# A change to a kernel

A Trainium2 kernel in raw Bass. Each change is traced through the code before it is run; then its result is given, and at the end why.

## The inputs

From the reference program:

~~~python
D_MODEL = 1024
BATCH = 1
SEQ = 128
DEPTH = 2
DEC_BATCH = 1
DEC_SEQ = 256
PAST_LEN = 128
GRID_W = 64
N_EVEN = (DEPTH + 1) // 2
N_ODD = DEPTH // 2
D_A = D_MODEL // 2
D_B = D_MODEL - D_A
A_HEADS = 4
A_DK = D_A // A_HEADS
A_DV = D_A // A_HEADS
B_HEADS = 8
B_DH = D_B // B_HEADS
NA_ROWS = 8
NA_COLS = 16
CHUNK = 32
Q_BLOCK = 128
CONV_W = 3
D_FF = ((8 * D_MODEL // 3 + 127) // 128) * 128
N_MOD = 9
AB_IN = 5 * D_A + 3 * D_B
EPS = 1e-6
LB_MAX = 1.0 - 1e-4
kernel_name = "hybrid_hgrn2_natten_shortconv_diffusion_step"
_drawn_inputs = setup_inputs
def setup_inputs(seed: int = 0) -> dict:
    key = jax.random.key(seed)
    ks = jax.random.split(key, 24)
    D = D_MODEL
    def nrm(k, shape, s):
        return jax.random.normal(k, shape, jnp.float32) * s
    return {
        'x_prompt': nrm(ks[0], (BATCH, SEQ, D), 1.0),
        'x_sample': nrm(ks[1], (DEC_BATCH, DEC_SEQ, D), 1.0),
        'c': nrm(ks[2], (DEC_BATCH, D), 1.0),
        'state_hgrn': nrm(ks[3], (DEC_BATCH, N_EVEN, 2, A_HEADS, A_DK, A_DV), 0.5),
        'cache_k': nrm(ks[4], (DEC_BATCH, N_EVEN, B_HEADS, PAST_LEN, B_DH), 1.0),
        'cache_v': nrm(ks[5], (DEC_BATCH, N_EVEN, B_HEADS, PAST_LEN, B_DH), 1.0),
        'c_ctx': nrm(ks[6], (D,), 1.0),
        'mod_w': nrm(ks[7], (DEPTH, D, N_MOD * D), D ** -0.5),
        'mod_b': nrm(ks[8], (DEPTH, N_MOD * D), 0.02),
        'norm_pre': 1.0 + nrm(ks[9], (DEPTH, 3, D), 0.02),
        'norm_post': 1.0 + nrm(ks[10], (DEPTH, 3, D), 0.02),
        'ffn_w_in': nrm(ks[11], (DEPTH, 2, D, 2 * D_FF), D ** -0.5),
        'ffn_w_out': nrm(ks[12], (DEPTH, 2, D_FF, D), D_FF ** -0.5),
        'ab_w_in': nrm(ks[13], (N_EVEN, D, AB_IN), D ** -0.5),
        'ab_w_out': nrm(ks[14], (N_EVEN, D_A + D_B, D), (D_A + D_B) ** -0.5),
        'a_lb': nrm(ks[15], (N_EVEN, 2, D_A), 1.0),
        'a_gnorm': 1.0 + nrm(ks[16], (N_EVEN, A_DV), 0.02),
        'b_rpb': nrm(ks[17], (N_EVEN, B_HEADS, 2 * NA_ROWS - 1, 2 * NA_COLS - 1), 0.1),
        'cv_w_in': nrm(ks[18], (N_ODD, D, 3 * D), D ** -0.5),
        'cv_conv': nrm(ks[19], (N_ODD, CONV_W, D), CONV_W ** -0.5),
        'cv_w_out': nrm(ks[20], (N_ODD, D, D), D ** -0.5),
    }
def setup_inputs(seed=0):
    import zlib
    import numpy as np
    out = dict(_drawn_inputs(seed))
    spreads = {}
    factors = {'norm_post': 2.95, 'a_gnorm': 4.979, 'b_rpb': 5.025}
    for name, (base, spread) in spreads.items():
        noise = np.random.default_rng([zlib.crc32(name.encode()), seed]).standard_normal(out[name].shape)
        drawn = base * np.exp(spread * noise) if base else spread * noise
        out[name] = __import__('jax').numpy.asarray(drawn.astype(out[name].dtype))
    for name, factor in factors.items():
        out[name] = (out[name] * factor).astype(out[name].dtype)
    return out
~~~

## The kernel

This version passes the check below. Parts that the changes do not touch are left out, as marked.

~~~python
from contextlib import ExitStack
import numpy as np
import concourse.bass as bass
from concourse import mybir
P = 128
D_MODEL, SEQ, DEC_SEQ, DEPTH = 1024, 128, 256, 2
NT = SEQ + DEC_SEQ
GROUPS = ((0, SEQ), (SEQ, NT))
KD = D_MODEL // P
D_FF = 2816
KF = D_FF // P
D_A = D_MODEL // 2
# ... lines 13 to 16 left out
TOKS = NT // P
UNITS = HEADS_A * TOKS
EPS = 1e-6
LB_MAX = 1.0 - 1e-4
# ... lines 21 to 26 stand in the diff
I32 = mybir.dt.int32
ALU = mybir.AluOpType
# ... lines 29 to 32 left out
SUBLAYERS = (("ffn", 0), ("even", 0), ("ffn", 1), ("ffn", 2), ("odd", 0), ("ffn", 3))
HALF = (0.5, 1.0, 0.5, 0.5, 1.0, 0.5)
BETWEEN = ("modB", "modD", "modE", "modH", "modJ")
MOD_GROUPS = {"mod0": 2, "modA": 1, "modK": 1, "modL": 1, "modB": 1, "modC": 6, "modD": 1, "modE": 1, "modG": 1,
              "modH": 1, "modI": 1, "modJ": 1}
def first_group(st):
    names = list(MOD_GROUPS)
    return sum(MOD_GROUPS[n] for n in names[:names.index(st)])
OPEN_BANK = (7, 6, 4, 7)
MOD_BANK = [7, 6, 7, 3, 2, 6, 5, 2, 3, 2, 3, 2, 6, 6, 7, 6, 0, 6]
# ... lines 43 to 46 left out
def constants():
# ... lines 48 to 57 left out
    order = np.concatenate([np.arange(64)[::-1], 64 + np.arange(64)[::-1]])
    return np.eye(P, dtype=np.float32), masks, window[order]
def ring_order():
    def run(st, a, b):
        return [(st, n) for n in range(a, b)]
    order = run("mod0", 0, 2) + run("in0", 0, 2) + run("mod0", 2, 8) + run("in0", 2, 22)
    order += run("modA", 0, 4) + run("out0", 0, 5) + run("modK", 0, 4) + run("out0", 5, 9) + run("modL", 0, 4)
    order += run("out0", 9, 12)
    for s in range(1, 6):
        kind, middle = SUBLAYERS[s][0], {3: ("modG", 4), 4: ("modI", 4)}
        order += run(f"in{s}", 0, 2) + run(BETWEEN[s - 1], 0, 4)
        if kind == "even":
            order += run(f"in{s}", 2, 6) + run("modC", 0, 2) + run(f"in{s}", 6, 7) + run("modC", 2, 4)
            order += run(f"in{s}", 7, 9) + run("modC", 4, 8) + run(f"in{s}", 9, 10)
            for q in range(4):
                order += run("modC", 8 + 4 * q, 12 + 4 * q) + run(f"in{s}", 10 + q, 11 + q)
            order += run(f"in{s}", 14, 16)
        else:
            order += run(f"in{s}", 2, IN_SLOTS[kind])
# ... lines 77 to 87 stand in the diff
            freed.append(("mod", mod))
        else:
            split += 1
            freed.append(("split", split))
    for st in stages:
        stages[st]["n"] = sum(1 for at in place if at[0] == st)
    return stages, freed, place
def trunk(nc, x_prompt, x_sample, c, state_hgrn, cache_k, cache_v, c_ctx, mod_w, mod_b, norm_pre, norm_post,
# ... lines 96 to 98 left out
    stages, freed, place = plan()
    ctx = ExitStack()
    with ctx:
        def sb(name, shape, dt=F32):
            return ctx.enter_context(nc.sbuf_tensor(name, shape, dt))
        def sem(name):
            return ctx.enter_context(nc.semaphore(name))
        X = sb("X", [P, KD, NT])
        RAW = sb("RAW", [P, RING, 8, 256])
        WH = sb("WH", [P, 4, 8, P], F32R)
        WL = sb("WL", [P, 4, 8, P], F32R)
        TT = sb("TT", [P, 4, NT])
        SQ = sb("SQ", [P, 2, NT])
        with nc.sbuf_tensor("BELOW_KPL", [P, 512], F32):
            with nc.sbuf_tensor("KPL", [P, 4, P], F32R) as KPL:
                pass
        SUMS = sb("SUMS", [P, 3 * NT])
        ACC, ROOT, RSTD = (SUMS[:, i * NT:(i + 1) * NT] for i in range(3))
        IDENT = sb("IDENT", [P, P])
        ONES = sb("ONES", [P, P])
# ... lines 119 to 122 left out
        ROWS = sb("ROWS", [P, 256])
        MOD = sb("MOD", [P, 144, 2])
        CA = sb("CA", [P, 6, KD, 2])
        CC = sb("CC", [P, 6, KD, 2])
# ... lines 127 to 133 stand in the diff
        HH = sb("HH", [P, KD, NT], F32R)
        HL = sb("HL", [P, KD, NT], F32R)
        MIX_WORDS = 17152
        with nc.sbuf_tensor("AH", [P, KF, NT], F32R) as AH:
            with nc.sbuf_tensor("AL", [P, KF, NT], F32R) as AL:
                pass
        with ExitStack() as over_mix:
            def under(name, *shape):
                return over_mix.enter_context(nc.sbuf_tensor(name, [P, *shape], F32R))
            BQH, BKH = under("BQH", 4, NT), under("BKH", 4, NT)
            under("BELOW_KPH", 4 * NT + 384)
# ... lines 145 to 150 stand in the diff
            v = MIX[:, at:at + n]
            if len(shape) == 2:
# ... lines 153 to 165 left out
        QF, KFW, FF, FB, KBW, V, G = (mix(AT0 + i * W15, 4, NT) for i in range(7))
# ... lines 167 to 170 left out
        ST = mix(3 * W15 + 384, 8, P)
# ... lines 172 to 176 left out
        CB, CG = mix(0, KD, PADDED), mix(KD * PADDED, KD, PADDED)
        U = mix(2 * KD * PADDED, 2, PADDED)
# ... lines 179 to 183 left out
        bank = [ctx.enter_context(nc.psum_tensor(f"bank{i}", [P, 512], F32)) for i in range(8)]
# ... lines 185 to 189 left out
        half_ready = sem("half_ready")
        half_used = sem("half_used")
# ... lines 192 to 194 left out
        mod_cols = sem("mod_cols")
# ... lines 196 to 208 left out
        stat_done = sem("stat_done")
# ... lines 210 to 216 left out
        h_ready = sem("h_ready")
# ... lines 218 to 222 left out
        out_done = sem("out_done")
        out_sqy = sem("out_sqy")
        sq_added = sem("sq_added")
        y_added = sem("y_added")
        xy_done = sem("xy_done")
        xy_added = sem("xy_added")
# ... lines 229 to 237 left out
        cat_hi, cat_ready = sem("cat_hi"), sem("cat_ready")
# ... lines 239 to 246 left out
        pads_set, conv_step, conv_done = sem("pads_set"), sem("conv_step"), sem("conv_done")
# ... lines 248 to 266 left out
                return cols(ab_w_out[0], n * 256), 8
            return cols((cv_w_in if st.startswith("in") else cv_w_out)[0], n * 256), 8
# ... lines 269 to 284 stand in the diff
        def split_dve(e, st, jj, nk, i=0):
            out = []
            p, _ = ring_at(st, jj)
# ... lines 288 to 297 stand in the diff
            kind = SUBLAYERS[int(st[-1])][0]
            return min(8, KF - 8 * (n % 3)) if kind == "ffn" and st.startswith("out") else 8
        def ahead(e, split, s, part, n):
            st, n2 = f"{part}{s}", n + 2
            if n2 >= stages[st]["n"]:
                if part == "out" and s == 5 or part == "in" and SUBLAYERS[s][0] == "even":
                    return [lambda: None] * 2
                st, n2 = f"in{s + 1}" if part == "out" else f"out{s}", n2 - stages[st]["n"]
            return split(e, st, n2, out_nk(st, n2))
        def ffn_pairs(e, body, after_first):
            body(0, 0)
            after_first()
            with e.Fori(0, 3) as i:
# ... lines 311 to 356 stand in the diff
            return bank[tau % 4 if tau < 12 else tau % 2 if tau < 24 else 4 + tau % 4]
        def two_halves(t, other, at, blocks, b, left=0, right=None):
            a, z = t.rearrange("p h n -> p (h n)"), other.rearrange("p h n -> p (h n)")
# ... lines 360 to 372 left out
        def _(sp):
            def load(st, jj, src, nk, i=0):
                p, _ = ring_at(st, jj)
# ... lines 376 to 383 left out
            for st, n in ring_order():
# ... lines 385 to 388 left out
                elif n == 8:
                    f, m = SUBLAYERS[int(st[-1])][1], stages[st]["m"]
                    w = ffn_w_in[f // 2, f % 2].rearrange("(k p) n -> p k n", p=P)
                    with sp.Fori(0, 2) as i:
                        for j in range(8, 14):
                            sp.wait_ge(half_ready, i * 12 + 2 * (m + j - RING + 1))
# ... lines 395 to 397 left out
        def _(pool):
            pool.memset(ONES[:], 1.0)
            pool.memset(COND[:], 0.0)
            pool.memset(W7[:], 1.0)
            pool.memset(EPSC[:], EPS).then_inc(const_set, 1)
            def first_splits(st):
                pool.wait_ge(half_ready, 2 * stages[st]["m"])
# ... lines 405 to 417 stand in the diff
            pool.dma_start(CV, cache_v[0, 0].rearrange("h t d -> t h d")).then_inc(ctx_landed, 16)
# ... lines 419 to 427 left out
            for h in range(HEADS_B):
# ... lines 429 to 433 left out
                pool.tensor_tensor(BIAS[h % 2], rows, WINDOW[:].rearrange("p (a b) -> p a b", a=1)
                                   .broadcast_to([P, 6, GRID_W]), ALU.add).then_inc(bias_ready, 1)
                if h < HEADS_B - 2:
                    pool.wait_ge(bias_ready, h + 1)
# ... lines 438 to 445 stand in the diff
            rows = [(PAR_MOD, mod_b.rearrange("l (t p) -> (l t) p", p=P)),
# ... lines 447 to 454 left out
            for r0, src in rows:
                done, n = 0, src.shape[0]
                while done < n:
                    tile, at = divmod(r0 + done, P)
                    k = min(n - done, P - at)
                    act.dma_start(PS[at:at + k, tile, :], src[done:done + k, :]).then_inc(setup_landed, 16)
# ... lines 461 to 472 left out
            def mod_rows_out(g):
                B = bank[MOD_BANK[g]]
# ... lines 475 to 483 left out
            def root(src, at, when):
                act.wait_ge(*when)
                act.activation(STAT[:, at, :], src, ACT.Sqrt, bias=EPSC[:, 0:1],
                               scale=1.0 / D_MODEL).then_inc(root_done, 1)
# ... lines 488 to 519 left out
            def tile_squares(s, st, n, b, d):
                act.wait_ge(half_used, used(st, n, b))
                B = bank[4 + d % 4]
# ... lines 523 to 525 left out
                act.activation(o2, cols3(B), ACT.Square).then_inc(out_sq, 1)
# ... lines 527 to 530 left out
                if d >= 3:
                    act.wait_ge(y_added, 6 * s + d - 2)
# ... lines 533 to 535 left out
            def tile_scaled(s, OUT, d):
                for g, (t0, t1) in enumerate(GROUPS):
                    a = act.activation(OUT[:, d, t0:t1], bank[4 + d % 4][:, t0:t1], ACT.Copy,
                                       scale=CC[:, s, d, g:g + 1])
                a.then_inc(out_done, 1)
            def out_tile(s, OUT, st, n, b, d):
                tile_squares(s, st, n, b, d)
# ... lines 543 to 554 stand in the diff
                if s == 5:
                    return
                root(STAT[:, 4, :], 5, (sum_step, 5 * (s + 1)))
                high_parts(s + 1, 2)
                mod_rows_out(between(s + 1))
            def ffn(s):
                f, st = SUBLAYERS[s][1], f"in{s}"
                def pair(i, j):
                    nxt = [split_act(act, st, j + 2 + q, 8, i) for q in range(2)] if j < 20 else \
                        [split_act(act, f"out{s}", q, 8) for q in range(2)]
                    base = 22 * f + j
                    for b in range(2):
                        nxt[0][b]()
                        act.wait_ge(half_used, i * 12 + used(st, j, b))
                        act.wait_ge(gated, i * 6 + (base + b + 1))
                        act.activation(TT[:, b, :], cols3(bank[b]), ACT.Silu).then_inc(silu_done, 1)
# ... lines 571 to 800 left out
        def _(dve):
# ... lines 802 to 846 left out
            def full(s, d):
                dve.wait_ge(h_scaled, 8 * s + d + 1)
                if d >= 2:
                    dve.wait_ge(h_ready, 8 * s + d - 1)
# ... lines 851 to 854 left out
            def low(s, d):
                dve.wait_ge(h_full, 8 * s + d + 1)
                dve.wait_ge(h_hi, 8 * s + d + 1)
                dve.tensor_tensor(HL[:, d, :], TT[:, 2 + d % 2, :], HH[:, d, :].bitcast(F32),
                                  ALU.subtract).then_inc(h_ready, 1)
            def add_terms(s, d, OUT):
                if d == 0 and s == 5:
                    return
                if d == 0:
# ... lines 864 to 870 stand in the diff
                dve.tensor_tensor(ACC[:], ACC[:], SQ[:, d % 2, :], ALU.add).then_inc(sq_added, 1)
# ... lines 872 to 874 left out
                dve.wait_ge(y_added, 6 * s + d - 1)
                dve.tensor_tensor(RSTD[:], RSTD[:], TT[:, 2 + d % 2, :], ALU.add).then_inc(y_added, 1)
                dve.wait_ge(out_done, 4 + 8 * s + d + 1)
                dve.wait_ge(xy_added, 6 * s + d - 1)
                dve.tensor_tensor(TT[:, 0, :], X[:, d, :], OUT[:, d, :], ALU.mult).then_inc(xy_done, 1)
                dve.wait_ge(xy_done, 8 * s + d + 1)
                dve.tensor_tensor(ROOT[:], ROOT[:], TT[:, 0, :], ALU.add).then_inc(xy_added, 1)
            def scale_y(s, OUT, d):
                dve.wait_ge(row_bcast, 2 * s + 2)
                dve.wait_ge(out_done, 4 + 8 * s + d + 1)
                dve.tensor_tensor(OUT[:, d, :], OUT[:, d, :], cols3(bank[4]), ALU.mult).then_inc(y_scaled, 1)
            def add_y(OUT, d, n):
# ... lines 887 to 895 stand in the diff
                one_over(0, 2 * s + 2)
                if s == 5:
                    scale_y(s, OUT, 0)
                    for d in range(KD):
                        if d < 7:
# ... lines 901 to 907 stand in the diff
                dve.tensor_tensor(a, sum_y2, r, ALU.mult).then_inc(sum_step, 1)
                dve.wait_ge(sum_step, 5 * s + 1)
                dve.scalar_tensor_tensor(a, sum_xy, 2.0, a, ALU.mult, ALU.add).then_inc(sum_step, 1)
                dve.wait_ge(sum_step, 5 * s + 2)
                dve.tensor_tensor(q, a, r, ALU.mult).then_inc(sum_step, 1)
# ... lines 913 to 925 left out
                for d in range(1, KD):
# ... lines 927 to 930 left out
                    low(s, d - 1)
# ... lines 932 to 938 stand in the diff
                    nxt = [split_dve(dve, st, j + 2 + q, 8, i) for q in range(2)] if j < 20 else \
                        [split_dve(dve, f"out{s}", q, 8) for q in range(2)]
# ... lines 941 to 943 left out
                    for b in range(2):
                        nxt[1][b]()
                        dve.wait_ge(silu_done, i * 6 + (2 + base + b + 1))
                        dve.wait_ge(half_used, i * 12 + used(st, j + 1, b))
                        dve.wait_ge(act_ready, i * 6 + (base + b + 1))
                        dve.tensor_tensor(TT[:, 2 + b, :], TT[:, b, :], cols3(bank[2 + b]),
                                          ALU.mult).then_inc(gated, 1)
                    for b in range(2):
                        dve.wait_ge(act_hi, i * 6 + (base + b + 1))
                        at = bass.ds(i * 6 + (j + b), 1)
                        dve.tensor_tensor(AL[:, at, :], TT[:, 2 + b:3 + b, :], AH[:, at, :].bitcast(F32),
                                          ALU.subtract).then_inc(act_ready, 1)
# ... lines 956 to 966 left out
            def even(s):
# ... lines 968 to 1120 left out
                for h in range(HEADS_A):
                    dve.wait_ge(o_root, h + 1)
                    dve.reciprocal(RSTD[:], ROOT[:]).then_inc(o_step, 1)
# ... lines 1124 to 1126 left out
                    dve.tensor_tensor(FF[:, h, :], FF[:, h, :], RSTD[:], ALU.mult).then_inc(o_step, 1)
                    dve.wait_ge(o_step, 3 * h + 2)
                    dve.scalar_tensor_tensor(FF[:, h, :], FF[:, h, :], PAR[:, PAR_GN:PAR_GN + 1], G[:, h, :],
                                             ALU.mult, ALU.mult).then_inc(o_step, 1)
                head_lo(HEADS_A - 1)
                dve.wait_ge(half_ready, 2 * stages[f"out{s}"]["m"] + 4)
                for n_ in range(3):
                    for b in range(2):
                        ahead(dve, split_dve, s, "out", n_)[b]()
# ... lines 1136 to 1146 stand in the diff
                    for g, (t0, t1) in enumerate(GROUPS):
                        x = dve.tensor_tensor(HL[:, d, t0:t1], CG[:, d, t0 + 1 + g:t1 + 1 + g],
                                              HH[:, d, t0:t1].bitcast(F32), ALU.subtract)
                    x.then_inc(cat_ready, 1)
                for tau in range(24):
                    if tau % 2 == 0:
                        for half in ahead(dve, split_dve, s, "in", tau // 2):
# ... lines 1154 to 1159 stand in the diff
                    if d == 6:
                        conv_lo(0)
# ... lines 1162 to 1166 left out
                    dve.wait_ge(half_used, used(f"in{s}", tau // 2, tau % 2))
# ... lines 1168 to 1231 left out
        def _(pe):
# ... lines 1233 to 1238 left out
            def mod_pair(st, n, steps=range(KD)):
                k = 4 * first_group(st) + n
                g, q = divmod(k, 4)
                (p0, uses0), (p1, uses1) = ring_at(st, n), ring_at(st, n + 1)
                if q == 0 and steps[0] == 0:
                    for earlier in range(g - 1, -1, -1):
                        if MOD_BANK[earlier] == MOD_BANK[g]:
                            pe.wait_ge(mod_cols, earlier + 1)
                            break
                pe.wait_ge(raw_landed[p0], 16 * (uses0 + 1))
                pe.wait_ge(raw_landed[p1], 16 * (uses1 + 1))
                at = (q // 2) * P
                for kk in steps:
                    for strip in range(4):
                        half = slice((strip % 2) * P, (strip % 2) * P + P)
                        mm = pe.matmul(bank[MOD_BANK[g]][32 * strip:32 * strip + 32, at:at + P], COND[:, kk, :],
                                       RAW[:, (p0, p1)[strip // 2], kk, half], start=(kk == 0), stop=(kk == KD - 1))
                if steps[-1] == KD - 1:
                    mm.then_inc(mod_used, 2)
            def open_piece(n):
                (p0, uses0), (p1, uses1) = ring_at("mod0", 2 * n), ring_at("mod0", 2 * n + 1)
                if n == 3:
                    pe.wait_ge(open_cols, 1)
                pe.wait_ge(raw_landed[p0], 16 * (uses0 + 1))
                pe.wait_ge(raw_landed[p1], 16 * (uses1 + 1))
                for kk in range(KD):
                    for strip in range(4):
                        half = slice((strip % 2) * P, (strip % 2) * P + P)
                        mm = pe.matmul(bank[OPEN_BANK[n]][32 * strip:32 * strip + 32, 0:P], COND[:, kk, :],
                                       RAW[:, (p0, p1)[strip // 2], kk, half], start=(kk == 0), stop=(kk == KD - 1))
                mm.then_inc(mod_used, 2)
            def open_turn(n):
                pick = IDENT[:].rearrange("p (q r) -> p q r", r=32)[:, :, 0:2]
                pe.wait_ge(open_rows, n + 1)
                pe.matmul(bank[OPEN_BANK[n]][:, 0:8].rearrange("p (q g) -> p q g", g=2),
                          ROWS[:, n % 2 * P:n % 2 * P + P], pick, start=True, stop=True).then_inc(open_turned, 1)
            def mod_turn(g):
                pick = IDENT[:].rearrange("p (q r) -> p q r", r=32)[:, :, 0:2]
                B = bank[MOD_BANK[g]]
                pe.wait_ge(mod_rows, g + 1)
                for h in range(2):
                    mm = pe.matmul(B[:, 8 * h:8 * h + 8].rearrange("p (q g) -> p q g", g=2),
                                   ROWS[:, h * P:(h + 1) * P], pick, start=True, stop=True)
                mm.then_inc(mod_turned, 1)
            def mod_group(st):
                mod_pair(st, 0)
                mod_pair(st, 2)
            def sums(B, src, weights, columns, opens=False, closes=False):
                for t in range(TOKS):
                    mm = pe.matmul(B[:, columns(t)], src[:, t * P:(t + 1) * P], weights(t),
                                   start=opens and t == 0, stop=closes and t == TOKS - 1)
                return mm
            def spread(B, at):
                for t in range(TOKS):
                    mm = pe.matmul(B[:, t * P:(t + 1) * P], STAT[:, at, t:t + 1].broadcast_to([P, P]), IDENT[:],
                                   start=True, stop=True)
                mm.then_inc(row_bcast, 1)
# ... lines 1296 to 1349 stand in the diff
                    base = 22 * f + j
                    if j == 0:
# ... lines 1352 to 1363 left out
                mods_at = {0: {-1: "modA", 3: "modK", 7: "modL"}, 3: {-1: "modG"}}.get(s, {})
                def quarter_pair(i, jj):
                    for j in jj:
                        r = j % 3
                        for b in range(2):
                            t = (2 * (j // 3) + b) % 4
                            if r == 0:
                                pe.wait_ge(out_done, i * 4 + (8 * s + 2 * (j // 3) + b + 1))
                            if b == 0:
# ... lines 1373 to 1402 stand in the diff
                        pe.wait_ge(s_exp, tau - 1)
                    elif tau == 26:
# ... lines 1405 to 1411 left out
                    part = AB_ORDER[tau // 2] // 2
                    if part not in (3, 7):
# ... lines 1414 to 1422 stand in the diff
                        for kk in range(KD):
                            pe.matmul(out, HH[:, kk, tok], WH[:, k:k + 2, kk, :], start=(kk == 0), stop=False)
                            pe.matmul(out, HL[:, kk, tok], WH[:, k:k + 2, kk, :], start=False, stop=False)
                            mm = pe.matmul(out, HH[:, kk, tok], WL[:, k:k + 2, kk, :], start=False,
                                           stop=(kk == KD - 1))
                    if tau % 2:
                        mm.then_inc(half_used, 2)
# ... lines 1430 to 1432 left out
                for tau in range(4, 12):
                    proj(tau)
                    if tau == 5:
                        pe.wait_ge(ctx_landed, 32)
                        pe.wait_ge(mod_cols, between(s) + 1)
# ... lines 1438 to 1558 left out
                pe.wait_ge(mod_cols, first_group("modD"))
# ... lines 1560 to 1566 left out
                for h in range(HEADS_A):
                    pe.wait_ge(st_ready, 4 * h + 4)
                    for t in (1, 2):
                        out = bank[h][:, t * P:(t + 1) * P]
                        first = (ST[:, h, :], KFW[:, h, P:2 * P])
                        last = (ST[:, 4 + h, :], KBW[:, h, P:2 * P])
                        pe.matmul(out, first[t - 1], QF[:, h, t * P:(t + 1) * P], start=False, stop=False)
                        mm = pe.matmul(out, last[2 - t], QB[:, h, t * P:(t + 1) * P], start=False, stop=(t == 2))
# ... lines 1575 to 1583 stand in the diff
                    pass
                out_small(s)
                turnover(s)
            def odd(s):
                first_four(s)
                mod_turn(between(s))
                for tau in range(4, 24):
# ... lines 1591 to 1593 left out
                        pe.wait_ge(proj_out, 32 + tau - 3)
# ... lines 1595 to 1601 stand in the diff
                pe.wait_ge(mod_cols, first_group("modI") + 1)
                turnover(s)
            pe.sem_inc(silu_done, 2)
            pe.sem_inc(out_done, 4)
            pe.wait_ge(cond_ready, 1)
            open_piece(0)
            pe.wait_ge(x_landed, 16 * TOKS)
# ... lines 1609 to 1649 left out
~~~

## The check

Each version is built for the chip and then run in the instruction-level simulator with its race detector on. The run must end, and the outputs must be finite and agree with the reference within bounds. A version can fail by a data race, a semaphore race, a deadlock, NaN or inf, wrong values, a read of memory that it has not written, or a refusal by the build. The simulator fills memory that was never written with NaN and refuses most reads of bytes that still belong to an earlier tile.

## Change 1, to the kernel above

~~~diff
--- before.py
+++ after.py
@@ -21,6 +21,7 @@
 LEVELS = 7
 PADDED = NT + 3
 RING = 6
+SUM_COLS = 48
 NEG = -1e30
 F32 = mybir.dt.float32
 F32R = mybir.dt.float32r
@@ -77,11 +78,13 @@
         order += run(middle[s][0], 0, middle[s][1]) if s in middle else []
         order += run(f"out{s}", 0, OUT_SLOTS[kind])
     return order
+def leads(st):
+    return st.startswith("in") and st != "in0"
 def plan():
     stages, freed, place, split, mod = {}, [], {}, 0, 0
     for st, n in ring_order():
         if st not in stages:
-            stages[st] = dict(m=split, q=mod)
+            stages[st] = dict(m=split, q=mod, apart=sum(1 for other in stages if leads(other)))
         place[st, n] = len(freed)
         if st.startswith("mod"):
             mod += 1
@@ -127,7 +130,7 @@
         LBT = sb("LBT", [P, 4, 8])
         SMALL = sb("SMALL", [P, 3, 4])
         STAT = sb("STAT", [P, 8, TOKS])
-        W7 = sb("W7", [P, 2, 2])
+        W7 = sb("W7", [P, 2, 2, SUM_COLS])
         EPSC = sb("EPSC", [P, 1])
         with nc.sbuf_tensor("OUTF", [P, KD, NT], F32) as OUTF:
             pass
@@ -145,6 +148,12 @@
             KPH = under("KPH", 4, P)
             under("BELOW_BQL", 512 + 5 * 4 * NT)
             BQL, BKL = under("BQL", 4, NT), under("BKL", 4, NT)
+        LEAD_AT = {s: (1792, 2816, 3840, 4864) if s in (2, 5) else (1792, 8448, 9472, 10496) for s in range(1, 6)}
+        def lead(at):
+            with ExitStack() as over:
+                over.enter_context(nc.sbuf_tensor(f"BELOW_LEAD{at}", [P, at], F32))
+                return over.enter_context(nc.sbuf_tensor(f"LEAD{at}", [P, 8, P], F32R))
+        LEAD = {at: lead(at) for at in sorted({at for s in LEAD_AT for at in LEAD_AT[s]})}
         MIX = sb("MIX", [P, MIX_WORDS])
         def mix(at, *shape):
             n = int(np.prod(shape))
@@ -269,16 +278,30 @@
         AB_ORDER = [10, 11, 12, 13, 14, 15, 2, 3, 4, 5, 0, 1, 6, 7, 8, 9]
         def used(st, n, b):
             return 4 + 2 * (stages[st]["m"] + n) + b + 1
+        def w_high(st, h):
+            if leads(st) and h < 2:
+                return LEAD[LEAD_AT[int(st[-1])][h]]
+            return WH[:, place_of(st, h)]
+        def w_low(st, h):
+            if leads(st) and h < 2:
+                return LEAD[LEAD_AT[int(st[-1])][2 + h]]
+            return WL[:, place_of(st, h)]
+        def place_of(st, h):
+            return (2 * (stages[st]["m"] - stages[st]["apart"]) + h - 2 * leads(st)) % 4
+        def place_free(st, h):
+            at = 2 * stages[st]["m"] + h
+            if leads(st) and h < 2:
+                return at - h
+            return at - 1 if leads(st) and h < 6 else at + 1
         def split_act(e, st, jj, nk, i=0):
             yield_b = []
             p, uses = ring_at(st, jj)
-            m = stages[st]["m"] + jj
             for b in range(2):
                 def half(b=b):
                     if b == 0:
                         e.wait_ge(raw_landed[p], (i + uses + 1) * 16)
-                    e.wait_ge(half_used, i * 12 + (2 * m + b + 1))
-                    e.activation(WH[:, (2 * m + b) % 4, 0:nk, :], RAW[:, p, 0:nk, b * P:(b + 1) * P],
+                    e.wait_ge(half_used, i * 12 + place_free(st, 2 * jj + b))
+                    e.activation(w_high(st, 2 * jj + b)[:, 0:nk, :], RAW[:, p, 0:nk, b * P:(b + 1) * P],
                                  ACT.Copy).then_inc(half_hi, 1)
                 yield_b.append(half)
             return yield_b
@@ -288,10 +311,10 @@
             m = stages[st]["m"] + jj
             for b in range(2):
                 def half(b=b):
-                    k = (2 * m + b) % 4
                     e.wait_ge(half_hi, i * 12 + (2 * m + b + 1))
-                    e.tensor_tensor(WL[:, k, 0:nk, :], RAW[:, p, 0:nk, b * P:(b + 1) * P],
-                                    WH[:, k, 0:nk, :].bitcast(F32), ALU.subtract).then_inc(half_ready, 1)
+                    e.tensor_tensor(w_low(st, 2 * jj + b)[:, 0:nk, :], RAW[:, p, 0:nk, b * P:(b + 1) * P],
+                                    w_high(st, 2 * jj + b)[:, 0:nk, :].bitcast(F32),
+                                    ALU.subtract).then_inc(half_ready, 1)
                 out.append(half)
             return out
         def out_nk(st, n):
@@ -311,46 +334,47 @@
                 for j in (2, 4, 6):
                     body(i, j)
             body(0, 20)
-        def pe_half(e, st, jj, xh, xl, nk, out, first, last, i=0):
+        def pe_half(e, st, jj, xh, xl, nk, out, first, last, i=0, within=None):
             H = 2 * stages[st]["m"] + jj
             e.wait_ge(half_ready, i * 12 + (H + 1))
-            k = H % 4
+            hi, lo = w_high(st, jj), w_low(st, jj)
             for kk in range(nk):
-                e.matmul(out, WH[:, k, kk, :], xh(kk), start=(first and kk == 0), stop=False)
-                e.matmul(out, WH[:, k, kk, :], xl(kk), start=False, stop=False)
-                mm = e.matmul(out, WL[:, k, kk, :], xh(kk), start=False, stop=(last and kk == nk - 1))
+                e.matmul(out, hi[:, kk, :], xh(kk), start=(first and kk == 0), stop=False)
+                e.matmul(out, hi[:, kk, :], xl(kk), start=False, stop=False)
+                mm = e.matmul(out, lo[:, kk, :], xh(kk), start=False, stop=(last and kk == nk - 1))
+                if within and kk in within:
+                    within[kk]()
             mm.then_inc(half_used, 1)
-        def pe_four(e, st, outs, order, high_ready, ready, tail):
+        def pe_four(e, st, outs, order, high_ready, ready, by_bank):
             H = 2 * stages[st]["m"]
-            kh = [(H + b) % 4 for b in range(4)]
-            high_ready(order[0])
-            for b in range(4):
-                e.wait_ge(half_ready, H + b + 1)
-                e.matmul(outs[b], WH[:, kh[b], order[0], :], HH[:, order[0], :], start=True, stop=False)
-                e.matmul(outs[b], WL[:, kh[b], order[0], :], HH[:, order[0], :], start=False, stop=False)
-            ready(order[0])
-            for b in range(4):
-                e.matmul(outs[b], WH[:, kh[b], order[0], :], HL[:, order[0], :], start=False, stop=False)
-            yield
-            for kk in order[1:len(order) - tail]:
+            hi, lo = [w_high(st, b) for b in range(4)], [w_low(st, b) for b in range(4)]
+            for n, kk in enumerate(order):
+                last = n == len(order) - 1
+                high_ready(kk)
+                if last and by_bank:
+                    ready(kk)
+                    for b in range(4):
+                        e.matmul(outs[b], hi[b][:, kk, :], HH[:, kk, :], start=False, stop=False)
+                        e.matmul(outs[b], lo[b][:, kk, :], HH[:, kk, :], start=False, stop=False)
+                        e.matmul(outs[b], hi[b][:, kk, :], HL[:, kk, :], start=False, stop=True).then_inc(half_used, 1)
+                    yield
+                    return
+                for b in range(4):
+                    if n == 0:
+                        e.wait_ge(half_ready, H + b + 1)
+                    e.matmul(outs[b], hi[b][:, kk, :], HH[:, kk, :], start=(n == 0), stop=False)
+                    e.matmul(outs[b], lo[b][:, kk, :], HH[:, kk, :], start=False, stop=False)
+                yield
                 ready(kk)
                 for b in range(4):
-                    e.matmul(outs[b], WH[:, kh[b], kk, :], HH[:, kk, :], start=False, stop=False)
-                    e.matmul(outs[b], WH[:, kh[b], kk, :], HL[:, kk, :], start=False, stop=False)
-                    e.matmul(outs[b], WL[:, kh[b], kk, :], HH[:, kk, :], start=False, stop=False)
+                    mm = e.matmul(outs[b], hi[b][:, kk, :], HL[:, kk, :], start=False, stop=last)
+                    if last:
+                        mm.then_inc(half_used, 1)
                 yield
-            for kk in order[len(order) - tail:]:
-                ready(kk)
-            for b in range(4):
-                for kk in order[len(order) - tail:]:
-                    last = kk == order[-1]
-                    e.matmul(outs[b], WH[:, kh[b], kk, :], HH[:, kk, :], start=False, stop=False)
-                    e.matmul(outs[b], WH[:, kh[b], kk, :], HL[:, kk, :], start=False, stop=False)
-                    mm = e.matmul(outs[b], WL[:, kh[b], kk, :], HH[:, kk, :], start=False, stop=last)
-                mm.then_inc(half_used, 1)
-            yield
         def cols3(t):
             return t[:, 0:NT]
+        def sum_of(B, k):
+            return B[:, 0:6 * SUM_COLS].rearrange("p (t k n) -> p t k n", t=TOKS, k=2)[:, :, k, 0]
         hh = lambda kk: HH[:, kk, :]
         hl = lambda kk: HL[:, kk, :]
         def ab_bank(tau):
@@ -405,13 +429,9 @@
                 for n in range(2):
                     for half in split_dve(pool, st, n, 8):
                         half()
-            def half_low(st):
-                pool.wait_ge(half_ready, 2 * stages[st]["m"] + 3)
-                split_dve(pool, st, 1, 8)[1]()
             first_splits("in0")
             pool.dma_start(LMASK[:], level_masks).then_inc(masks_landed, 16)
             pool.dma_start(WINDOW[:], window_mask).then_inc(masks_landed, 16)
-            half_low("in1")
             pool.wait_ge(masks_landed, 16 * 2)
             pool.wait_ge(h_ready, 16)
             pool.dma_start(CKR, cache_k[0, 0].rearrange("h t d -> t h d")).then_inc(ctx_landed, 16)
@@ -438,8 +458,6 @@
                     bias_load(h + 2)
             pool.wait_ge(pv_done, 24)
             pool.dma_start(ST, state_hgrn[0, 0].rearrange("w h k v -> k (w h) v")).then_inc(state_landed, 16)
-            for s in range(2, 6):
-                half_low(f"in{s}")
         @block.scalar
         def _(act):
             act.dma_start(IDENT[:], identity).then_inc(setup_landed, 16)
@@ -543,12 +561,12 @@
                 tile_scaled(s, OUT, d)
             def turnover(s, OUT, n):
                 st = f"out{s}"
-                nxt = ahead(act, split_act, s, "out", n)
+                if s < 5:
+                    for half in split_act(act, f"in{s + 1}", 1, 8):
+                        half()
                 out_tile(s, OUT, st, n, 0, 6)
-                nxt[0]()
                 tile_squares(s, st, n, 1, 7)
-                nxt[1]()
-                root(bank[0][:, 0:6].rearrange("p (t k) -> p k t", k=2)[:, 0, :], 0, (stat_done, 2 * s + 1))
+                root(sum_of(bank[0], 0), 0, (stat_done, 2 * s + 1))
                 if s < 5:
                     act.wait_ge(xy_done, 8 * s + 8)
                 tile_scaled(s, OUT, 7)
@@ -864,7 +882,8 @@
                     dve.wait_ge(out_done, 4 + 8 * s + 1)
                     dve.tensor_tensor(ROOT[:], X[:, 0, :], OUT[:, 0, :], ALU.mult).then_inc(xy_done, 1)
                     dve.wait_ge(coef_ready, 3 * s + 3)
-                    dve.tensor_tensor(W7[:, :, 1], CC[:, s, 7, :], CC[:, s, 7, :], ALU.mult)
+                    last = CC[:, s, 7, :].rearrange("p (g n) -> p g n", n=1).broadcast_to([P, 2, SUM_COLS])
+                    dve.tensor_tensor(W7[:, :, 1, :], last, last, ALU.mult)
                     return
                 dve.wait_ge(out_sq, 8 * s + d + 1)
                 dve.wait_ge(sq_added, 6 * s + d - 1)
@@ -887,9 +906,10 @@
                 dve.wait_ge(y_scaled, n)
                 dve.tensor_tensor(X[:, d, :], X[:, d, :], OUT[:, d, :], ALU.add).then_inc(x_new, 1)
             def turnover(s, OUT, n):
+                if s < 5:
+                    for half in split_dve(dve, f"in{s + 1}", 1, 8):
+                        half()
                 add_terms(s, 6, OUT)
-                if s < 5:
-                    split_dve(dve, f"in{s + 1}", 1, 8)[0]()
                 if s < 5:
                     dve.wait_ge(out_sq, 8 * s + 8)
                     dve.tensor_tensor(TT[:, 1, :], X[:, 7, :], cols3(bank[7]), ALU.mult).then_inc(xy_done, 1)
@@ -901,7 +921,7 @@
                             scale_y(s, OUT, d + 1)
                         add_y(OUT, d, 8 * s + d + 1)
                     return
-                sum_y2, sum_xy = bank[0][:, 0:6].rearrange("p (t k) -> p k t", k=2)[:, 1, :], bank[1][:, 0:3]
+                sum_y2, sum_xy = sum_of(bank[0], 1), sum_of(bank[1], 0)
                 r, a, q = STAT[:, 1, :], STAT[:, 2, :], STAT[:, 3, :]
                 dve.wait_ge(rstd_done, 2 * s + 2)
                 dve.wait_ge(stat_done, 2 * s + 2)
@@ -932,7 +952,6 @@
                     if d == 1:
                         full(s, d)
                 low(s, KD - 1)
-                dve.wait_ge(half_ready, 2 * stages[f"in{s}"]["m"] + 4)
             def ffn(s):
                 f, st = SUBLAYERS[s][1], f"in{s}"
                 def pair(i, j):
@@ -1136,11 +1155,13 @@
                         add_terms(s, 2 * n_ + b, OUTM)
                 turnover(s, OUTM, 3)
             def odd(s):
-                for t in (CB, CG, U):
-                    for at in (0, SEQ + 1, PADDED - 1):
-                        x = dve.memset(t[:, :, at:at + 1], 0.0)
-                x.then_inc(pads_set, 1)
-                dve.wait_ge(pads_set, 1)
+                def pads():
+                    dve.wait_ge(half_used, used(f"in{s}", 1, 1))
+                    for t in (CB, CG, U):
+                        for at in (0, SEQ + 1, PADDED - 1):
+                            x = dve.memset(t[:, :, at:at + 1], 0.0)
+                    x.then_inc(pads_set, 1)
+                    dve.wait_ge(pads_set, 1)
                 def conv_lo(d):
                     dve.wait_ge(cat_hi, 8 + d + 1)
                     dve.wait_ge(conv_done, d + 1)
@@ -1154,6 +1175,8 @@
                             half()
                     if tau == 3:
                         coefficients(between(s))
+                    if tau == 6:
+                        pads()
                     if tau < 16:
                         continue
                     d = tau - 16
@@ -1296,54 +1319,58 @@
             def first_four(s):
                 steps = pe_four(pe, f"in{s}", [cols3(bank[b]) for b in range(4)], range(KD),
                                 lambda kk: pe.wait_ge(h_hi, 8 * s + kk + 1),
-                                lambda kk: pe.wait_ge(h_ready, 8 * s + kk + 1), 1)
+                                lambda kk: pe.wait_ge(h_ready, 8 * s + kk + 1), False)
                 if s == 0:
                     open_piece(1)
-                next(steps)
-                if s == 0:
-                    open_turn(1)
-                if s:
-                    mod_pair(BETWEEN[s - 1], 2, range(2 if SUBLAYERS[s - 1][0] == "ffn" else 5, KD))
-                for kk, _ in enumerate(steps, 1):
-                    if s == 0 and kk in (1, 3):
-                        open_piece((kk + 3) // 2)
-                    if s == 0 and kk in (2, 4):
-                        open_turn((kk + 2) // 2)
+                for n, _ in enumerate(steps):
+                    if s and n < 4:
+                        fill(s - 1, 12 + n, 13 + n)
+                    if s == 0 and n in (1, 5, 9):
+                        open_turn((n + 3) // 4)
+                    if s == 0 and n in (3, 7):
+                        open_piece((n + 5) // 4)
+            def fill(s, a, b):
+                for n in (0, 2):
+                    k0, k1 = max(a, 4 * n), min(b, 4 * n + KD)
+                    if k0 < k1:
+                        mod_pair(BETWEEN[s], n, range(k0 - 4 * n, k1 - 4 * n))
+            one = lambda t: ONES[:, 0:SUM_COLS]
+            group = lambda t: min(t, 1)
+            def sum_at(t, k):
+                return slice((2 * t + k) * SUM_COLS, (2 * t + k + 1) * SUM_COLS)
+            def sums_early(s):
+                def squares():
+                    pe.wait_ge(sq_added, 6 * s + 6)
+                    sums(bank[0], ACC, one, lambda t: sum_at(t, 0), opens=True)
+                def squares_y():
+                    pe.wait_ge(y_added, 6 * s + 6)
+                    sums(bank[0], RSTD, one, lambda t: sum_at(t, 1))
+                def products():
+                    pe.wait_ge(xy_added, 6 * s + 6)
+                    sums(bank[1], ROOT, one, lambda t: sum_at(t, 0), opens=True)
+                steps = (2, 3, 4) if SUBLAYERS[s][0] == "ffn" else (3, 4, 6)
+                return dict(zip(steps, (squares, squares_y, products) if s < 5 else (squares,)))
             def turnover(s):
-                early = 0 if SUBLAYERS[s][0] == "ffn" else 3
-                if early:
+                if s < 5:
                     pe.wait_ge(out_done, 4 + 8 * s + 7)
-                    mod_pair(BETWEEN[s], 0, range(early))
-                one = lambda t: ONES[:, 0:1]
-                group = lambda t: min(t, 1)
-                pe.wait_ge(sq_added, 6 * s + 6)
-                sums(bank[0], ACC, one, lambda t: slice(2 * t, 2 * t + 1), opens=True)
-                if s < 5:
-                    pe.wait_ge(y_added, 6 * s + 6)
-                    sums(bank[0], RSTD, one, lambda t: slice(2 * t + 1, 2 * t + 2))
-                    pe.wait_ge(xy_added, 6 * s + 6)
-                    sums(bank[1], ROOT, one, lambda t: slice(t, t + 1), opens=True)
+                    fill(s, 0, 2)
                 pe.wait_ge(out_sq, 8 * s + 8)
                 if s < 5:
-                    sums(bank[0], SQ[:, 1, :], lambda t: W7[:, group(t), :], lambda t: slice(2 * t, 2 * t + 2),
-                         closes=True).then_inc(stat_done, 1)
+                    sums(bank[0], SQ[:, 1, :], lambda t: W7[:, group(t), :, :].rearrange("p k n -> p (k n)"),
+                         lambda t: slice(2 * t * SUM_COLS, 2 * (t + 1) * SUM_COLS), closes=True).then_inc(stat_done, 1)
                     pe.wait_ge(xy_done, 8 * s + 8)
-                    sums(bank[1], TT[:, 1, :], lambda t: CC[:, s, 7, group(t):group(t) + 1],
-                         lambda t: slice(t, t + 1), closes=True).then_inc(stat_done, 1)
+                    sums(bank[1], TT[:, 1, :], lambda t: CC[:, s, 7, group(t):group(t) + 1].broadcast_to([P, SUM_COLS]),
+                         lambda t: sum_at(t, 0), closes=True).then_inc(stat_done, 1)
                 else:
-                    sums(bank[0], SQ[:, 1, :], one, lambda t: slice(2 * t, 2 * t + 1),
-                         closes=True).then_inc(stat_done, 1)
+                    sums(bank[0], SQ[:, 1, :], one, lambda t: sum_at(t, 0), closes=True).then_inc(stat_done, 1)
                 pe.wait_ge(rstd_done, 2 * s + 2)
                 spread(bank[4], 1)
                 if s == 5:
                     return
-                st = BETWEEN[s]
-                pe.wait_ge(out_done, 4 + 8 * s + 7)
-                mod_pair(st, 0, range(early, early + 3))
+                fill(s, 2, 6)
                 pe.wait_ge(rstd_done, 2 * s + 3)
                 spread(bank[5], 6)
-                mod_pair(st, 0, range(early + 3, KD))
-                mod_pair(st, 2, range(early + 2))
+                fill(s, 6, 12)
             def ffn(s):
                 f, st = SUBLAYERS[s][1], f"in{s}"
                 def pair(i, j):
@@ -1373,30 +1400,28 @@
                                 pe.wait_ge(act_ready, 2 + 22 * f + min(8 * r + 8, KF))
                             pe_half(pe, st, 2 * j + b, lambda kk: AH[:, 8 * r + kk, :],
                                     lambda kk: AL[:, 8 * r + kk, :], out_nk(st, j), cols3(bank[4 + t]),
-                                    r == 0, r == 2, i)
+                                    r == 0, r == 2, i, sums_early(s) if (j, b) == (11, 1) else None)
                 if mods_at:
                     mod_group(mods_at[-1])
-                    for n in range(12):
-                        if n - 4 in mods_at:
-                            pe.wait_ge(mod_cols, first_group(mods_at[n - 4]) + 1)
-                        quarter_pair(0, [n])
-                        if n - 1 in mods_at:
-                            mod_turn(first_group(mods_at[n - 1]))
-                        if n in mods_at:
-                            mod_group(mods_at[n])
-                else:
-                    with pe.Fori(0, 2) as i:
-                        quarter_pair(i, range(6))
+                for n in range(12):
+                    if n - 4 in mods_at:
+                        pe.wait_ge(mod_cols, first_group(mods_at[n - 4]) + 1)
+                    quarter_pair(0, [n])
+                    if n - 1 in mods_at:
+                        mod_turn(first_group(mods_at[n - 1]))
+                    if n in mods_at:
+                        mod_group(mods_at[n])
                 turnover(s)
-            def out_four(s, order, ready):
+            def out_four(s, order, high_ready, ready):
                 pe.wait_ge(out_done, 8 * s + 4)
-                return pe_four(pe, f"out{s}", [cols3(bank[4 + b]) for b in range(4)], order, ready, ready, 1)
+                return pe_four(pe, f"out{s}", [cols3(bank[4 + b]) for b in range(4)], order, high_ready, ready, True)
             def out_small(s):
                 for n in range(2, 4):
                     for b in range(2):
                         d = 2 * n + b
                         pe.wait_ge(out_done, 8 * s + d + 1)
-                        pe_half(pe, f"out{s}", d, hh, hl, 8, cols3(bank[4 + d % 4]), True, True)
+                        pe_half(pe, f"out{s}", d, hh, hl, 8, cols3(bank[4 + d % 4]), True, True,
+                                within=sums_early(s) if d == 7 else None)
             def even(s):
                 def proj(tau):
                     if tau in (24, 25):
@@ -1414,9 +1439,8 @@
                         pe_half(pe, f"in{s}", tau, hh, hl, 8, cols3(ab_bank(tau)), True, True)
                         return
                     j = tau // 2
-                    H = 2 * (stages[f"in{s}"]["m"] + j)
-                    k = H % 4
-                    pe.wait_ge(half_ready, H + 2)
+                    k = place_of(f"in{s}", 2 * j)
+                    pe.wait_ge(half_ready, 2 * (stages[f"in{s}"]["m"] + j) + 2)
                     for t in ((0, 1), (2,))[tau % 2]:
                         out = ab_bank(tau)[:, (t % 2) * 256:(t % 2) * 256 + 256].rearrange("p (b n) -> p b n", b=2)
                         tok = slice(t * P, (t + 1) * P)
@@ -1575,9 +1599,11 @@
                     mm.then_inc(o_mm, 1)
                     if h >= 1:
                         head_stat(h - 1)
-                def cat_wait(kk):
-                    pe.wait_ge(cat_ready, kk - 4 + 1 if kk >= 4 else 4 + kk + 1)
-                steps = out_four(s, (4, 5, 6, 7, 0, 1, 2, 3), cat_wait)
+                def cat_count(kk):
+                    return kk - 4 + 1 if kk >= 4 else 4 + kk + 1
+                steps = out_four(s, (4, 5, 6, 7, 0, 1, 2, 3), lambda kk: pe.wait_ge(cat_hi, cat_count(kk)),
+                                 lambda kk: pe.wait_ge(cat_ready, cat_count(kk)))
+                next(steps)
                 next(steps)
                 head_stat(HEADS_A - 1)
                 for _ in steps:
@@ -1595,7 +1621,8 @@
                     pe_half(pe, f"in{s}", tau, hh, hl, 8, cols3(bank[tau % 4]), True, True)
                 pe.wait_ge(conv_step, 4 * 4 + 1)
                 mod_group("modI")
-                for _ in out_four(s, range(KD), lambda kk: pe.wait_ge(cat_ready, 8 + kk + 1)):
+                for _ in out_four(s, range(KD), lambda kk: pe.wait_ge(cat_hi, 8 + kk + 1),
+                                  lambda kk: pe.wait_ge(cat_ready, 8 + kk + 1)):
                     pass
                 mod_turn(first_group("modI"))
                 out_small(s)
~~~

### Trace

1. The diff in order.
- `SUM_COLS = 48` is new. `leads(st)` holds for in1 to in5. `plan` records `apart`, the number of leading stages seen earlier.
- `W7` grows from [P,2,2] to [P,2,2,48].
- `LEAD_AT`/`LEAD` are F32R overlays of [P,8,P] (1024 words) inside MIX.
- `w_high`, `w_low`, `place_of` and `place_free` choose LEAD or WH/WL and the `half_used` count to wait for.
- `split_act`, `split_dve`, `pe_half` and `pe_four` use them. `pe_four` now separates the HH and HL products and yields twice per kk, except at the last kk under `by_bank`.
- `sum_of` reads the statistics at a stride of 96 columns.
- Pool's `half_low` is removed, and DVE splits both halves of slot 1.
- `turnover` on ACT and DVE splits slot 1 first. `odd` on DVE moves the pads to tau 6.
- `first_four`, `fill`, `sums_early` and `turnover` on PE regroup the modulation and the sums over banks 0, 1 and 6.
- The PE out loop of ffn is unrolled. `out_four` takes `high_ready`. `even` uses `place_of`.

2. Do the places in WH stay cyclic? For a leading stage, h=2 gives 2(m-apart)+0, h=3 gives +1, and so on. The following out stage has `apart` one higher, so its h=0 gives 2(m-apart_old)-2, which continues after the 2n-2 halves placed. Pairs k:k+2 in `even` start at an even place, 0 or 2, so they never run past 3. Within Fori the step is 12 halves, a multiple of 4.

3. Are the free counts right? Half index x is finished at `half_used >= x+5`, from `used`. Normally at+1 means x = at-4. For leading h=2..5, four places back skips h=0,1, so x = at-6 and the count is at-1, as coded. At h=6 the previous holder is h=2, which is at-4, count at+1. Correct.

4. Does the LEAD write come after the last MIX reader? `return at - h` gives 2m, so index 2m-5 is finished. After ffn, out has 24 halves. Index 2m-5 is half 19, slot 9, r=0, the last reader of AH/AL tiles 0..7. AH 0..7 is words 0..3071, and AL 0..7 is 8448..11519. LEAD at 1792, 8448, 9472 and 10496 lies inside exactly those, ending at 2816 and 11520. After even or odd, out has 8 halves, and 2m-5 is the end of `out_four`, past the making of every cat part. OUTM's address is in left-out lines; the printed lines do not show whether 1792..5887 misses it.

5. Who overwrites LEAD too early? In ffn, AL[0] (word 8448) is written only after `half_used` for slot 1, which comes after h=1. In even, taus 0..3 are q: BQH is 0..1535 and BQL begins at 13696, so neither meets LEAD; BKH (1536..3071) comes from tau 4. In odd, the high part of h=0 at 1792 lies under CB, and CB's first data wait for half 0 used. The high part of h=1 is at 8448, beyond U's end at 6966. Pads would overwrite LEAD, but `dve.wait_ge(half_used, used(f"in{s}", 1, 1))` stands before them. The CKR/CV loads wait for `h_ready` 16, before `first_four` of s=1 ends; their addresses are left out.

6. Can slot 1 deadlock? ACT waits 2m+1 and 2m+2, indices 2m-4 and 2m-3: slot 10 of ffn, or halves 4 and 5 of a short out. PE reaches these without tile 6. DVE then waits for `half_hi`, which ACT gives before tile 6. Raw slots in{s+1} 0 and 1 sit six places after out slots 8 and later, already split. Nothing closes a cycle.

7. Early sums: d=7's half waits `sq_added`, `y_added` and `xy_added` at 6s+6, all from `add_terms(6)`. That needs tile 6, whose half PE finished earlier. `turnover` then waits `out_done` for tile 6 before `fill` writes bank 6 (MOD_BANK 6 for groups 5, 12, 13, 15, 17). Steps 2,3,4 exist with nk=6, and 3,4,6 with nk=8.

8. The sums in banks: six blocks of 48 are 288 columns, below 512. Only the first sum in each bank starts, and the others find clear bits and overwrite, then the closing sums add, which the Trainium skill's PSUM page describes for disjoint columns. W7's slice 96t..96t+95 matches `sum_at(t,0)` and `(t,1)`. `sum_of` reads columns 96t and 96t+48. For s=5, k=1 is neither written nor read.

9. Does bank 0 still hold modI in odd? MOD_BANK[16]=0, and the wait `mod_cols, first_group("modI") + 1` now stands after `out_small`, inside which `squares` opens bank 0. What stands directly before it is `sq_added` 6s+6 from DVE. If DVE waits for modI's `mod_cols` ahead of `add_terms(6)`, its `sq_added` carries that order to PE. The DVE lines after tau 16 of `odd` are left out, so that position is not shown. `add_terms` follows the slot 1 splits in DVE's turnover, and coefficients belong to code before it elsewhere (`coefficients(between(s))` at tau 3).

10. `fill` coverage: 0..1, 2..5, 6..11, then 12..15 in `first_four`. n=0 maps 0..7 and n=2 maps 8..15, so each step is met once, and `stop` with the increment of 2 falls at 7 and 15.

11. Can step 15 deadlock? It follows yield n=3, so it needs `h_hi` and `h_ready` at 8s+2. ACT makes `high_parts(s + 1, 2)` before `mod_rows_out`, so the high parts are there. DVE's `low(s,1)` runs in the d=2 trip, perhaps behind the scaling of part 2. If that scaling waits for something that ACT issues only after `mod_rows_out`, the cycle closes. TT's two-deep use makes scaling two ahead possible, but the lines are left out. This stays open.

12. Space: W7 adds 188 words, 752 bytes. The printed large tensors make about 51,300 words (205 KB) of 208 KiB. Several small tensors are left out, so the total cannot be formed. LEAD itself adds nothing, ending at 11520 of 17152.

13. New operands: the CC broadcast over 48 columns is an fp32 moving operand of step 0 from SBUF. The DVE product into W7 has shapes [P,2,48] throughout. `sum_of` gives [P,3] from one PSUM source. The overlays are written as F32R and read through a bitcast to F32 by DVE. The steps raise no objection.

14. Weighing: no printed line gives a certain fault. Open are the scaling order of step 11 (deadlock), bank 0 with modI (race), and hidden addresses. The riskiest new access is LEAD over live AH/AL, closed by `return at - h`, which lands exactly on the last r=0 half. The counts fit so exactly that the forecast is a pass, with deadlock the leading alternative.

Verdict before the run: it passes the check (chance of passing: 64 in 100).

### Result

The version passed the check. It also gave the right result on a Trainium2 chip.

## Why change 1 passed

A near version failed with a data race:

~~~text
RaceCondition: Single-core race (core 0)
WRITE(MIX) without proper synchronization with prior op READ(LEAD1792) which is PE instruction #7361, but this WRITE is only synchronized with PE instructions through #7264.
Prior Instruction I-12771 :  PE Matmult wait:S[h_ready]>=37 out=[dt.float32@bank0_set:[[512, 128], [1, 384]]] in=[dt.float32r@HL_set+1536:[[3072, 128], [1, 384]], dt.float32r@LEAD1792_set+512:[[1024, 128], [1, 128]]] start_tensor_calc=False stop_tensor_calc=False tile_size=(128, 128) tile_position=(0, 0) 
Current Instruction I-5466 : DVE Memset out=[dt.float32@MIX_set:[[17152, 128], [387, 8]]] mode=Const constant=0 
~~~

From that version to this one:

~~~diff
--- before.py
+++ after.py
@@ -1156,9 +1156,11 @@
                 turnover(s, OUTM, 3)
             def odd(s):
-                for t in (CB, CG, U):
-                    for at in (0, SEQ + 1, PADDED - 1):
-                        x = dve.memset(t[:, :, at:at + 1], 0.0)
-                x.then_inc(pads_set, 1)
-                dve.wait_ge(pads_set, 1)
+                def pads():
+                    dve.wait_ge(half_used, used(f"in{s}", 1, 1))
+                    for t in (CB, CG, U):
+                        for at in (0, SEQ + 1, PADDED - 1):
+                            x = dve.memset(t[:, :, at:at + 1], 0.0)
+                    x.then_inc(pads_set, 1)
+                    dve.wait_ge(pads_set, 1)
                 def conv_lo(d):
                     dve.wait_ge(cat_hi, 8 + d + 1)
@@ -1174,4 +1176,6 @@
                     if tau == 3:
                         coefficients(between(s))
+                    if tau == 6:
+                        pads()
                     if tau < 16:
                         continue
~~~

The place most easily broken is the high part of half 0 in `LEAD[1792]`. For s = 4 it occupies MIX words 1792 to 2815, while `CB` occupies 0 to 3095, so some pad columns of its rows 4 to 7 fall inside. The rule comes from the message: a write needs an ordering after the earlier read of the same bytes.

In the near version `odd` cleared the pads at once, waiting for no use of the lead weights. The message names that pair. The DVE Memset `[[17152, 128], [387, 8]]` has the row step of `CB`, and the PE read is `LEAD1792_set+512`, kk = 4, with `h_ready>=37` = 8·4+4+1. DVE was ordered with PE only through #7264, and the read was #7361.

The passing version defers `pads()` to tau 6 and opens it with `dve.wait_ge(half_used, used(f"in{s}", 1, 1))`. That count is 2m+8. `pe_four` increments `half_used` only on the last kk of each bank, so all four first halves are finished by then. The wait cannot close a cycle: DVE has already made the halves of slots 0 and 1 that PE needs. The splits into LEAD are held by `return at - h`, where index 2m-5 is the last half with r = 0 after an ffn, or the end of `out_four` otherwise.

The trace in hindsight. The forecast was right. Step 5 decided it, quoting the pad wait, the kind of order that the near run shows the pads need; step 4 closed the other side, though step 14 ranked that as riskiest.

Step 6 is false in "sit six places after out slots 8 and later". With `RING = 6`, slots 0 and 1 after ffn s = 2 or 3 sit six places after out slots 6 and 7; after s = 0, after `modL` slots 1 and 2.

Steps 4 (OUTM's address), 5 (CKR/CV and the first CB data), 9 (modI's columns) and 11 (scaling order) rested on left-out lines. The simulator pass shows no fault there in that run, and the chip gave the right result. The build settles step 12's space.

To carry over. When weights are placed over a region that later code also clears, check every early write there, pad memsets included, for an ordering after the last matmul that reads the weights in the same bytes, and where that ordering is a wait on a count, check that the count covers all halves that read those bytes.
